# Two transformer layers with attention, retention, convolutional feed-forward and expert routing

A Trainium2 kernel in raw Bass, and a series of changes to it. Each change is traced through the code, then its result is given.

The kernel runs two layers over 256 tokens with one hand-written instruction stream per engine, ordered by counting semaphores. The sync engine streams weights into a three-slot ring, `ring_mem`, and `load` reuses a slot only when the semaphore and count in `used` show that its readers have finished. In the first feed-forward a loop of `NF // 2` iterations loads two halves of `up_slot`, multiplies them into `ps[:, 4 + u]`, lets the scalar engine apply the last convolution tap and the vector engine the two others, and stores the gated product in `yT`. A later loop of `E` iterations loads `win` and `wout` per expert, computes blocks of 64 token slots with `hidden`, `back` and `combine`, and repeats blocks under `pe.If` when an expert has more tokens. Several semaphores are primed with one increment before a loop, so that a wait at `j + 1` or `e + 1` names the completion of the previous iteration.

## The inputs

The reference program's inputs, by name, type and shape:

~~~text
x: float32 [1, 256, 1024]
mix_pre_norm: float32 [1, 1024]
w_in: float32 [1, 1024, 2816]
attn_sinks: float32 [1, 8]
w_out: float32 [1, 1024, 1024]
mix_post_norm: float32 [1, 1024]
ffn_pre_norm: float32 [1, 1024]
w_up: float32 [1, 1024, 5632]
conv_w: float32 [1, 3, 5632]
conv_b: float32 [1, 5632]
w_down: float32 [1, 2816, 1024]
ffn_post_norm: float32 [1, 1024]
ln_in_g_2: float32 [1024]
ln_in_b_2: float32 [1024]
w_in_2: float32 [1, 1024, 5120]
b_gate_2: float32 [1, 2048]
lambda_q1_2: float32 [1, 64]
lambda_k1_2: float32 [1, 64]
lambda_q2_2: float32 [1, 64]
lambda_k2_2: float32 [1, 64]
subln_w_2: float32 [1, 128]
rel_bias_2: float32 [1, 8, 257]
w_branch_a_2: float32 [1, 512, 1024]
w_branch_b_2: float32 [1, 512, 1024]
w_out_2: float32 [1, 1024, 1024]
ln1_g_2: float32 [1, 1024]
ln1_b_2: float32 [1, 1024]
w_router_2: float32 [1, 1024, 32]
b_router_2: float32 [1, 32]
w_exp_in_2: float32 [1, 32, 1024, 2048]
b_exp_in_2: float32 [1, 32, 2048]
w_exp_out_2: float32 [1, 32, 1024, 1024]
b_exp_out_2: float32 [1, 32, 1024]
ln2_g_2: float32 [1, 1024]
ln2_b_2: float32 [1, 1024]
~~~

## The kernel

This version passes the check below. Parts that the changes do not touch are left out, as marked.

~~~python
from contextlib import ExitStack
import numpy as np
import concourse.bass as bass
from concourse import mybir
F32 = mybir.dt.float32
I32 = mybir.dt.int32
U32 = mybir.dt.uint32
ALU = mybir.AluOpType
ACT = mybir.ActivationFunctionType
AX = mybir.AxisListType
P = 128
D = 1024
SEQ = 256
T = SEQ // P
KD = D // P
HEAD = 64
RET_HEADS, RET_DIM = 4, 128
F_UP = 2816
NF = F_UP // P
E = 32
FE = 1024
SLOTS = 64
NB = SEQ // SLOTS
HALF = 512
KEYS = P + 2 * P
NEG = -1e30
RMS_EPS, GN_EPS, LN_EPS = 1e-6, 1e-6, 1e-5
ALPHA = 2.0 ** 0.25
LAM_INIT = 0.8 - 0.6
ALIBI_HEADS, BAND_HEADS = 4, 8
REL = 128
PAD = REL
ROW = PAD + 2 * REL + 1
IDENT, AEYE, FLIP, TRI, ONES, IOTA, OWN, EXPI = 0, 128, 256, 384, 512, 640, 704, 736
STAY = 768
# ... lines 36 to 38 left out
NCOL = 208
def tables():
# ... lines 41 to 71 left out
    for h in range(ALIBI_HEADS):
        slope = 2.0 ** (-8.0 * (h + 1) / ALIBI_HEADS)
        for t, (a, n) in enumerate(((0, P), (P, SEQ))):
            q, k = np.arange(P)[:, None] + P * t, np.arange(n)[None, :]
            alibi[:, h, a:a + n] = np.where(k // 64 <= q // 64, -slope * np.abs(q - k), NEG)
    return {"tab_stay": stay, "tab_mix1": t1, "tab_alibi": alibi}
EVENTS = """
# ... lines 79 to 81 left out
sq_done h_ready cols_ps cols_ready hT_ps hT_act hT_dve
proj_ps proj_act kva_ready
scores_ps biased exps_done probs_ready turn_ps turn_ev pv_ps pv_out
rot_ready inner_ps decay_ready ret_ps ret_ready
mixed_ps post_ready
up0_ps up1_ps aff0 aff1 conv0 conv1 gelu0 gelu1 y0 y1 down_ps
slot_used gates_ready branch_ps merged_ready out_ps
rows_ready logits_ps sel_ready rank_ps counts_ready bias_zeroed residual_ps
win_used wout_used experts_done final_ready out_done
""".split()
BLOCK_EVENTS = "slots_ready gt_src gather_ps gt_ps xT_ready gt_ready gu_ps g_ready sig_ready u_ready gu_ready a_ready aT_ps aT_ready y_ps y_ready combined".split()
def program(nc, ins, out):
    x_dram = ins["x"].rearrange("b (t p) d -> p (b t) d", p=P)
    out_dram = out.rearrange("b (t p) d -> p (b t) d", p=P)
    with ExitStack() as ctx:
        s = {n: ctx.enter_context(nc.semaphore(n)) for n in EVENTS}
        main = {n: ctx.enter_context(nc.semaphore("m_" + n)) for n in BLOCK_EVENTS}
        more = {n: ctx.enter_context(nc.semaphore("x_" + n)) for n in BLOCK_EVENTS}
        win_in = [ctx.enter_context(nc.semaphore(f"win{k}_in")) for k in range(KD)]
        wout_in = [ctx.enter_context(nc.semaphore(f"wout{k}_in")) for k in range(KD)]
        ring_mem = ctx.enter_context(nc.sbuf_tensor("ring_mem", [P, 3 * 4096], F32))
        big_mem = ctx.enter_context(nc.sbuf_tensor("big_mem", [P, KD * 2 * FE + KD * D], F32))
        def sb(name, *shape, dt=F32):
            return ctx.enter_context(nc.sbuf_tensor(name, [P, *shape], dt))
# ... lines 106 to 125 left out
        m1 = carve(big_mem, attn + [
            ("qT", (4, SEQ)), ("kva", (3 * SEQ,)), ("qraw", (T, HALF)), ("kraw", (T, HALF)), ("swap", (T, HALF)),
            ("qrot", (T, HALF)), ("krot", (T, HALF)), ("qrT", (4, SEQ)), ("krT", (4, SEQ)), ("vr", (T, HALF)),
            ("gate", (T, HALF)), ("inner", (RET_HEADS, KEYS)), ("ret", (T, HALF)), ("catT", (KD, SEQ)), ("tab", (TAB1,))])
        ff = carve(big_mem, attn + [("yT", (NF, SEQ)), ("conv", (2, 2, SEQ)), ("gelu", (2, SEQ))])
        m2 = carve(big_mem, attn + [
            ("qaT", (4, SEQ)), ("kaT", (4, SEQ)), ("va", (T, HALF)), ("qbT", (4, SEQ)), ("kbT", (4, SEQ)), ("vb", (T, HALF)),
# ... lines 133 to 155 left out
        rows = sb("rows", ROW)
        stat = sb("stat", 64)
        bn = sb("bn", 32)
        usum = sb("usum", 12, 16)
        lam = sb("lam", 8)
        lg = sb("lg", T, E)
        top = sb("top", T, 8)
        topi = sb("topi", T, 8, dt=U32)
        topf = sb("topf", T, 8)
        sel = sb("sel", T, E)
        gate = sb("gate", T, E)
        pos = sb("pos", T, E)
        posb = sb("posb", T, E, NB)
        ssum = sb("ssum", 8)
        cnt = sb("cnt", E, dt=I32)
        rows_dram = nc.dram_tensor("rows_dram", (BAND_HEADS, ROW), F32).ap()
        ident = stay[:, IDENT:IDENT + P]
        aeye = stay[:, AEYE:AEYE + P]
        tri = stay[:, TRI:TRI + P]
        ones = stay[:, ONES:ONES + P]
        ps = ctx.enter_context(nc.psum_tensor("ps", [P, 8, 512], F32))
        block = ctx.enter_context(nc.Block())
        def both(banks):
            return ps[:, banks:banks + 2, :].rearrange("p a b -> p (a b)")
        UP = 8
        def uses(n):
            return len([i for i in range(n % 3, n + 1, 3) if i != UP])
        used = dict(enumerate([("proj_ps", c) for c in (2, 3, 5, 7, 9, 11)] + [("slot_used", 1), ("mixed_ps", 2), ("up1_ps", NF // 2 + 1)]
                              + [("slot_used", c) for c in range(2, 7)] + [("down_ps", 1)]
                              + [("proj_ps", c) for c in range(16, 36, 2)] + [("branch_ps", KD)] * 2 + [("slot_used", 7)]))
        def landed(eng, n):
            eng.wait_ge(s[f"slot{n % 3}_in"], 16 * uses(n))
        def w_cols(name, c0, n):
            return ins[name][0].rearrange("(k p) n -> p k n", p=P)[:, :, c0:c0 + n]
        def w_rows(name, k0, k):
            return ins[name][0].rearrange("(k p) n -> p k n", p=P)[:, k0:k0 + k, :]
        mix1_cols = [(0, 512), (512, 256), (768, 512), (1280, 512), (1792, 512), (2304, 512)]
        win_x = ins["w_exp_in_2"].rearrange("l e (k p) n -> (l e) k p n", p=P)
        wout_x = ins["w_exp_out_2"].rearrange("l e (k p) n -> (l e) k p n", p=P)
        @block.sync
        def _(sp):
            def load(n, src):
                if n >= 3:
                    sp.wait_ge(s[used[n - 3][0]], used[n - 3][1])
                kind = rows4 if src.shape[1] <= 4 else cols8
                dst = kind[n % 3][:, :src.shape[1], :src.shape[2]]
                sp.dma_start(dst, src).then_inc(s[f"slot{n % 3}_in"], 16)
            sp.dma_start(x[:], x_dram).then_inc(s["x_in"], 16)
            for n, (c0, w) in enumerate(mix1_cols):
                load(n, w_cols("w_in", c0, w))
            for n in range(2):
                load(6 + n, w_cols("w_out", HALF * n, HALF))
            w_up = ins["w_up"][0].rearrange("(k p) (g f) -> p k g f", p=P, g=2)
            sp.wait_ge(s[used[UP - 3][0]], used[UP - 3][1])
            with sp.Fori(0, NF // 2) as j:
                for u in range(2):
                    sp.wait_ge(s[f"up{u}_ps"], j + 1)
                    for g in range(2):
                        sp.dma_start(up_slot[u][:, :, g, :], w_up[:, :, g, bass.ds(2 * P * j + P * u, P)]).then_inc(s[f"up{u}_in"], 16)
            for c in range(6):
                load(9 + c, w_rows("w_down", 4 * c, min(4, NF - 4 * c)))
                if c == 1:
                    sp.dma_start(m2["alibi"], ins["tab_alibi"]).then_inc(s["tab2_in"], 16)
                    sp.wait_ge(s["rows_out"], 16)
                    src = rows_dram[:, :].rearrange("h r -> (h r)")
                    toep = bass.AP(src.tensor, 1, [[1, P], [ROW, BAND_HEADS], [1, SEQ]])
                    sp.dma_start(toep_flipped, toep).then_inc(s["toep_in"], 16)
            for c in range(10):
                load(15 + c, w_cols("w_in_2", HALF * c, HALF))
                if c == 2:
                    sp.wait_ge(s["h_ready"], 3)
                    for i, name in enumerate(("ln1_g_2", "ln1_b_2", "ln2_g_2", "ln2_b_2")):
                        sp.dma_start(bc[:, i, :], ins[name].partition_broadcast(P).rearrange("p a d -> p (a d)")).then_inc(s["ln12_in"], 16)
            load(25, w_rows("w_branch_a_2", 0, 4))
            load(26, w_rows("w_branch_b_2", 0, 4))
            for n in range(2):
                load(27 + n, w_cols("w_out_2", HALF * n, HALF))
            sp.wait_ge(s["merged_ready"], KD)
            with sp.Fori(0, E) as e:
                sp.wait_ge(s["win_used"], e + 1)
                for k in range(KD):
                    sp.dma_start(win[:, k, :], win_x[e, k]).then_inc(win_in[k], 16)
                sp.wait_ge(s["wout_used"], e + 1)
                for k in range(KD):
                    sp.dma_start(wout[:, k, :], wout_x[e, k]).then_inc(wout_in[k], 16)
            for t in range(T):
                sp.wait_ge(s["final_ready"], t + 1)
                sp.dma_start(out_dram[:, t, :], h[:, t, :]).then_inc(s["out_done"], 16)
            sp.wait_ge(s["out_done"], 16 * T)
        @block.gpsimd
        def _(pool):
            pool.wait_ge(s["rows_in"], 16)
            nc.gpsimd.tensor_copy(rows[0:BAND_HEADS, 0:PAD], rows[0:BAND_HEADS, PAD:PAD + 1].broadcast_to([BAND_HEADS, PAD])).then_inc(s["rows_ready"], 1)
            pool.wait_ge(s["out_ps"], T)
            nc.gpsimd.memset(moe["bias"], 0.0).then_inc(s["bias_zeroed"], 1)
        @block.tensor
        def _(pe):
            mm = nc.tensor.matmul
            def to_hT(n, src):
                pe.wait_ge(s["h_ready"], n + 1)
                for k in range(KD):
                    for t in range(T):
                        last = nc.tensor.transpose(ps[:, k // 2, 256 * (k % 2) + P * t:256 * (k % 2) + P * (t + 1)],
                                                   src[:, t, P * k:P * (k + 1)], ident)
                    if k % 2:
                        last.then_inc(s["hT_ps"], 1)
                pe.wait_ge(s["hT_act"], 4 * (n + 1))
                pe.wait_ge(s["hT_dve"], 4 * (n + 1))
            def proj_T(n, bank, w_of, waits):
                landed(pe, n)
                pe.wait_ge(s["proj_act"], waits)
                for c in range(4):
                    for k in range(KD):
                        last = mm(ps[:, bank + c // 2, 256 * (c % 2):256 * (c % 2) + SEQ], w_of(k, c), hT[:, k, :],
                                  start=(k == 0), stop=(k == KD - 1))
                    if c % 2:
                        last.then_inc(s["proj_ps"], 1)
            def proj_tok(n, bank, waits):
                landed(pe, n)
                pe.wait_ge(s["proj_act"], waits)
                for t in range(T):
                    for k in range(KD):
                        last = mm(ps[:, bank + t, :], hT[:, k, P * t:P * (t + 1)], cols8[n % 3][:, k, :], start=(k == 0), stop=(k == KD - 1))
                    last.then_inc(s["proj_ps"], 1)
            def scores(u):
                b = 4 + 2 * (u % 2)
# ... lines 282 to 294 left out
            def turn(u):
                b = 4 + 2 * (u % 2)
                pe.wait_ge(s["probs_ready"], u + 1)
                for m in range(1 if 4 <= u < 8 else 2):
                    for c in range(3):
                        last = nc.tensor.transpose(ps[:, b + m, P * c:P * (c + 1)],
                                                   m1["score"][:, u % 2, KEYS * m + P * c:KEYS * m + P * (c + 1)], ident)
                last.then_inc(s["turn_ps"], 1)
# ... lines 303 to 325 left out
            def attend(j, lo, hi):
                if lo <= j - 2 < hi:
                    weigh(j - 2)
                if lo <= j - 1 < hi:
                    turn(j - 1)
                if lo <= j < hi:
                    scores(j)
# ... lines 333 to 337 left out
            def w_tile(n):
                return lambda k, c: cols8[n % 3][:, k, P * c:P * (c + 1)]
# ... lines 340 to 346 left out
            for t in range(T):
                for k in range(KD):
                    last = mm(ps[:, 3, P * t:P * (t + 1)], hT[:, k, P * t:P * (t + 1)], cols8[1][:, k, P:2 * P],
                              start=(k == 0), stop=(k == KD - 1))
            last.then_inc(s["proj_ps"], 1)
            pe.wait_ge(s["proj_act"], 2)
            pe.wait_ge(s["kva_ready"], 1)
# ... lines 354 to 362 left out
            def rot_T(n, src, need):
                pe.wait_ge(s["rot_ready"], n + 1)
                pe.wait_ge(s["proj_act"], need)
                for hd in range(RET_HEADS):
                    for t in range(T):
                        last = nc.tensor.transpose(ps[:, 2 + hd // 2, 256 * (hd % 2) + P * t:256 * (hd % 2) + P * (t + 1)],
                                                   src[:, t, P * hd:P * (hd + 1)], ident)
                last.then_inc(s["proj_ps"], 1)
            rot_T(0, m1["qrot"], 6)
            attend(5, 0, 4)
# ... lines 373 to 384 left out
                pe.wait_ge(s["decay_ready"], r + 1)
                for m in range(2):
                    hd = 2 * r + m
                    v = [m1["vr"][:, t, P * hd:P * (hd + 1)] for t in range(T)]
                    w = m1["inner"][:, hd, :]
                    mm(ps[:, b, P * m:P * (m + 1)], w[:, 0:P], v[0], start=True, stop=True)
                    mm(ps[:, b, SEQ + P * m:SEQ + P * (m + 1)], w[:, P:SEQ], v[0], start=True, stop=False)
                    last = mm(ps[:, b, SEQ + P * m:SEQ + P * (m + 1)], w[:, SEQ:KEYS], v[1], start=False, stop=True)
                last.then_inc(s["ret_ps"], 1)
            pe.wait_ge(s["ret_ready"], 2)
            for hd in range(RET_HEADS):
                for t in range(T):
                    last = nc.tensor.transpose(ps[:, hd // 2, 256 * (hd % 2) + P * t:256 * (hd % 2) + P * (t + 1)],
                                               m1["ret"][:, t, P * hd:P * (hd + 1)], ident)
            last.then_inc(s["proj_ps"], 1)
            pe.wait_ge(s["proj_act"], 13)
            for n in range(2):
                landed(pe, 6 + n)
                for t in range(T):
                    for k in range(KD):
                        last = mm(ps[:, 2 - 2 * t + n, :], m1["catT"][:, k, P * t:P * (t + 1)], cols8[(6 + n) % 3][:, k, :],
                                  start=(k == 0), stop=(k == KD - 1))
                    if n == 1:
                        last.then_inc(s["mixed_ps"], 1)
                if n == 0:
                    last.then_inc(s["slot_used"], 1)
            to_hT(1, h)
            for u in range(2):
                pe.sem_inc(s[f"up{u}_ps"], 1)
            with pe.Fori(0, NF // 2) as j:
                for u in range(2):
                    pe.wait_ge(s[f"up{u}_in"], 32 * j + 32)
                    pe.wait_ge(s[f"conv{u}"], j + 1)
                    for g in range(2):
                        for k in range(KD):
                            last = mm(ps[:, 4 + u, SEQ * g:SEQ * (g + 1)], up_slot[u][:, k, g, :], hT[:, k, :], start=(k == 0), stop=(k == KD - 1))
                    last.then_inc(s[f"up{u}_ps"], 1)
            pe.wait_ge(s["y0"], NF // 2 + 1)
            pe.wait_ge(s["y1"], NF // 2 + 1)
            for c in range(6):
                landed(pe, 9 + c)
                for k in range(4 * c, min(4 * c + 4, NF)):
                    for t in range(T):
                        for n in range(2):
                            last = mm(ps[:, 2 * t + n, :], ff["yT"][:, k, P * t:P * (t + 1)], rows4[(9 + c) % 3][:, k % 4, HALF * n:HALF * (n + 1)],
                                      start=(k == 0), stop=(k == NF - 1))
                last.then_inc(s["slot_used" if c < 5 else "down_ps"], 1)
            pe.wait_ge(s["toep_in"], 16)
            for i in range(4):
                last = mm(ps[:, 4 + i, :], stay[:, FLIP:FLIP + P], toep_flipped[:, 2 * i:2 * i + 2, :], start=True, stop=True)
            last.then_inc(s["toep_ps"], 1)
            to_hT(2, h)
            proj_T(15, 0, w_tile(15), 13)
            proj_T(16, 2, w_tile(16), 13)
            pe.wait_ge(s["proj_act"], 17)
            pe.wait_ge(s["toep_ready"], 1)
            attend(4, 4, 12)
            proj_tok(17, 0, 15)
            attend(5, 4, 12)
            proj_T(18, 2, w_tile(18), 17)
            pe.wait_ge(s["proj_act"], 19)
            attend(6, 4, 12)
            proj_T(19, 0, w_tile(19), 19)
            attend(7, 4, 12)
            proj_tok(20, 2, 21)
            pe.wait_ge(s["proj_act"], 23)
# ... lines 451 to 462 left out
            for hd in range(4):
                for t in range(T):
                    last = nc.tensor.transpose(ps[:, hd // 2, 256 * (hd % 2) + P * t:256 * (hd % 2) + P * (t + 1)],
                                               m2["oD"][:, t, P * hd:P * (hd + 1)], ident)
            last.then_inc(s["proj_ps"], 1)
            attend(13, 4, 12)
            pe.wait_ge(s["proj_act"], 34)
# ... lines 470 to 472 left out
            for m in range(KD):
                if m >= 2:
                    pe.wait_ge(s["merged_ready"], m - 1)
                for i, (src, n) in enumerate(((m2["oaT"], 25), (m2["obT"], 26))):
                    for k in range(4):
                        last = mm(ps[:, 2 + m % 2, SEQ * i:SEQ * (i + 1)], rows4[n % 3][:, k, P * m:P * (m + 1)], src[:, k, :],
# ... lines 479 to 481 left out
            for n in range(2):
# ... lines 483 to 489 left out
                if n == 0:
                    last.then_inc(s["slot_used"], 1)
            to_hT(3, h1)
            pe.wait_ge(s["router_in"], 16)
# ... lines 494 to 528 left out
                            last = mm(ps[SLOTS * c:SLOTS * (c + 1), 4 + f, :], moe["xT"][:, k, :], win[:, k, col:col + HALF],
                                      start=False, stop=(k == KD - 1))
                last.then_inc(ev["gu_ps"], 1)
                pe.wait_ge(ev["gt_ready"], n)
                pe.wait_ge(ev["a_ready"], n)
                for c in range(4):
                    last = nc.tensor.transpose(ps[:, 7, P * c:P * (c + 1)], moe["a"][:, P * c:P * (c + 1)], ident)
                last.then_inc(ev["aT_ps"], 1)
                pe.wait_ge(ev["aT_ready"], n)
            def back(ev, n, b, fresh):
                aT = moe["aT"][:, b, :].rearrange("p (c z m) -> p c z m", c=4, z=2)
                for c in range(2):
                    mm(ps[SLOTS * c:SLOTS * (c + 1), 4, :], moe["own"], moe["bias"][:, 2 * FE + HALF * c:2 * FE + HALF * (c + 1)], start=True, stop=False)
                for k in range(KD):
                    if fresh is not None:
                        pe.wait_ge(wout_in[k], fresh)
                    for c in range(2):
                        last = mm(ps[SLOTS * c:SLOTS * (c + 1), 4, :], aT[:, k % 4, k // 4, :], wout[:, k, HALF * c:HALF * (c + 1)],
                                  start=False, stop=(k == KD - 1))
                last.then_inc(ev["y_ps"], 1)
            def combine(ev, n, b):
                pe.wait_ge(ev["y_ready"], n)
                for t in range(T):
                    for c in range(2):
                        r = slice(SLOTS * c, SLOTS * (c + 1))
                        last = mm(ps[:, 2 * t + c, :], moe["GT"][r, b, P * t:P * (t + 1)], moe["y"][r, :], start=False, stop=False, skip_group_check=True)
                last.then_inc(ev["combined"], 1)
            pe.sem_inc(s["win_used"], 1)
            pe.sem_inc(s["wout_used"], 1)
            pe.wait_ge(s["counts_ready"], 1)
            pe.wait_ge(s["bias_in"], 32)
            more_hidden = pe.alloc_register("pe_more_hidden")
            more_back = pe.alloc_register("pe_more_back")
            pe.reg_mov(more_hidden, 0)
            pe.reg_mov(more_back, 0)
            with pe.Fori(0, E) as e:
                count = pe.value_load(cnt[0:1, bass.ds(e, 1)], min_val=0, max_val=SEQ)
                hidden(main, e + 1, 0, 16 * e + 16)
                for b in range(1, NB):
                    with pe.If(count > SLOTS * b):
                        pe.reg_add(more_hidden, more_hidden, 1)
                        hidden(more, pe.snap(more_hidden, min_val=1, max_val=E * NB), b, None)
                pe.sem_inc(s["win_used"], 1)
                back(main, e + 1, 0, 16 * e + 16)
                combine(main, e + 1, 0)
                for b in range(1, NB):
                    with pe.If(count > SLOTS * b):
                        pe.reg_add(more_back, more_back, 1)
                        n = pe.snap(more_back, min_val=1, max_val=E * NB)
                        back(more, n, b, None)
                        combine(more, n, b)
                pe.sem_inc(s["wout_used"], 1)
            pe.drain().then_inc(s["experts_done"], 1)
        @block.scalar
        def _(act):
            run = nc.scalar.activation
            act.dma_start(stay[:], ins["tab_stay"]).then_inc(s["tab_stay_in"], 16)
            cw = ins["conv_w"][0].rearrange("w (f p) -> (w f) p", p=P)
            act.dma_start(stage[0:88, 0, :], cw[0:88]).then_inc(s["cols_in"], 16)
            act.dma_start(stage[PRE1:PRE1 + 8, 0, :], ins["mix_pre_norm"][0].rearrange("(f p) -> f p", p=P)).then_inc(s["cols_in"], 16)
            act.dma_start(stage[PRE2:PRE2 + 8, 0, :], ins["ffn_pre_norm"][0].rearrange("(f p) -> f p", p=P)).then_inc(s["cols_in"], 16)
            act.dma_start(stage[BGATE:BGATE + 16, 0, :], ins["b_gate_2"][0].rearrange("(f p) -> f p", p=P)).then_inc(s["cols_in"], 16)
            act.dma_start(stage[0:44, 1, :], cw[88:132]).then_inc(s["cols_in"], 16)
            act.dma_start(stage[44:88, 1, :], ins["conv_b"][0].rearrange("(f p) -> f p", p=P)).then_inc(s["cols_in"], 16)
            act.dma_start(m1["tab"], ins["tab_mix1"]).then_inc(s["tab1_in"], 16)
            act.dma_start(sinks[:], ins["attn_sinks"].partition_broadcast(P).rearrange("p a d -> p (a d)")).then_inc(s["small_in"], 16)
            for i, name in enumerate(("lambda_q1_2", "lambda_k1_2", "lambda_q2_2", "lambda_k2_2")):
                act.dma_start(lamv[:, i, :], ins[name].partition_broadcast(P).rearrange("p a d -> p (a d)")).then_inc(s["small_in"], 16)
            act.dma_start(subw[:], ins["subln_w_2"].partition_broadcast(P).rearrange("p a d -> p (a d)")).then_inc(s["small_in"], 16)
            act.dma_start(brow[:], ins["b_router_2"].partition_broadcast(P).rearrange("p a d -> p (a d)")).then_inc(s["small_in"], 16)
            for i, name in enumerate(("mix_post_norm", "ffn_post_norm")):
                act.dma_start(bc[:, i, :], ins[name].partition_broadcast(P).rearrange("p a d -> p (a d)")).then_inc(s["small_in"], 16)
            for i, name in enumerate(("ln_in_g_2", "ln_in_b_2")):
                act.dma_start(bc[:, 2 + i, :], ins[name].partition_broadcast(P)).then_inc(s["small_in"], 16)
            act.dma_start(router[:], ins["w_router_2"][0].rearrange("(k p) e -> p k e", p=P)).then_inc(s["router_in"], 16)
            act.dma_start(rows[0:BAND_HEADS, PAD:ROW], ins["rel_bias_2"][0]).then_inc(s["rows_in"], 16)
            roots = [0]
            def root(place):
                roots[0] += 1
                act.wait_ge(s["square_ready"], roots[0])
                run(place, place, ACT.Sqrt).then_inc(s["root_ready"], 1)
            def norm_roots():
                for t in range(T):
                    root(bn[:, 16 * t + 13:16 * t + 14])
            def squares(src, n):
                for t in range(T):
                    last = run(h[:, t, :], src(t), ACT.Square, accum_out=stat[:, 2 * n + t:2 * n + t + 1])
                    last.then_inc(s["sq_done"], 1)
                root(stat[:, 2 * n:2 * n + 2])
            def act_hT(n, scale):
                for k in (0, 1, 4, 5):
                    act.wait_ge(s["hT_ps"], 4 * n + k // 2 + 1)
                    sc = 1.0 if scale is None else cols[:, scale + k:scale + k + 1]
                    run(hT[:, k, :], ps[:, k // 2, SEQ * (k % 2):SEQ * (k % 2 + 1)], ACT.Copy, scale=sc).then_inc(s["hT_act"], 1)
            def copied(n, dst, src):
                act.wait_ge(s["proj_ps"], n)
                run(dst, src, ACT.Copy).then_inc(s["proj_act"], 1)
            def exps(u):
                act.wait_ge(s["biased"], u + 1)
                for m in range(2):
                    for t in range(T):
                        a, n = KEYS * m + P * t, P * (t + 1)
                        sc = m1["score"][:, u % 2, a:a + n]
                        c = 2 * m + t
                        last = run(sc, sc, ACT.Exp, bias=usum[:, u, 4 + c:5 + c], accum_out=usum[:, u, 8 + c:9 + c])
                if u < 4:
                    last = run(usum[:, u, 0:4], usum[:, u, 0:4], ACT.Exp)
                last.then_inc(s["exps_done"], 1)
            def turned(u):
                act.wait_ge(s["turn_ps"], u + 1)
                b, maps = 4 + 2 * (u % 2), 1 if 4 <= u < 8 else 2
                run(m1["turned"][:, u % 2, 0:KEYS * maps].rearrange("p (m c) -> p m c", m=maps), ps[:, b:b + maps, 0:KEYS], ACT.Copy).then_inc(s["turn_ev"], 1)
# ... lines 641 to 651 left out
            def attend(j, lo, hi):
                if lo <= j - 2 < hi:
                    values(j - 2)
                if lo <= j - 1 < hi:
                    turned(j - 1)
                if lo <= j < hi:
                    exps(j)
            def two(buf, a):
                return buf[:, a:a + 2, :].rearrange("p a b -> p (a b)")
# ... lines 661 to 671 left out
            attend(1, 0, 4)
            for t in range(T):
                copied(6 + t, m1["kraw"][:, t, :], ps[:, 2 + t, :])
            attend(2, 0, 4)
            for t in range(T):
                copied(8 + t, m1["vr"][:, t, :], ps[:, t, :])
            attend(3, 0, 4)
            for t in range(T):
                act.wait_ge(s["proj_ps"], 10 + t)
                run(m1["gate"][:, t, :], ps[:, t, :], ACT.Silu).then_inc(s["proj_act"], 1)
            attend(4, 0, 4)
            copied(12, m1["qrT"].rearrange("p a b -> p (a b)"), both(2))
            attend(5, 0, 4)
            copied(13, m1["krT"].rearrange("p a b -> p (a b)"), both(2))
            for r in range(2):
                root(stat[:, 17 + 8 * r:24 + 8 * r:2])
            copied(14, m1["catT"][:, 4:8, :].rearrange("p a b -> p (a b)"), both(0))
            for t in range(T):
                act.wait_ge(s["mixed_ps"], t + 1)
                run(h[:, t, :], both(2 - 2 * t), ACT.Square, accum_out=stat[:, 2 + t:3 + t]).then_inc(s["sq_done"], 1)
            for t in range(T):
                root(stat[:, 2 + t:3 + t])
            act.wait_ge(s["post_ready"], 2)
            squares(lambda t: x[:, t, :], 2)
            act_hT(1, PRE2)
            with act.Fori(0, NF // 2) as j:
                for u in range(2):
                    act.wait_ge(s[f"up{u}_ps"], j + 2)
                    act.wait_ge(s[f"y{u}"], j + 1)
                    for g in range(2):
                        f = 2 * j + u + NF * g
                        last = run(ff["conv"][:, u, g, :], ps[:, 4 + u, SEQ * g:SEQ * (g + 1)], ACT.Identity,
                                   bias=cols[:, bass.ds(CBIAS + f, 1)], scale=cols[:, bass.ds(TAP2 + f, 1)])
                    last.then_inc(s[f"aff{u}"], 1)
                for u in range(2):
                    act.wait_ge(s[f"conv{u}"], j + 2)
                    run(ff["gelu"][:, u, :], ff["conv"][:, u, 0, :], ACT.Gelu_apprx_tanh).then_inc(s[f"gelu{u}"], 1)
            for t in range(T):
                act.wait_ge(s["down_ps"], 1)
                run(h[:, t, :], both(2 * t), ACT.Square, accum_out=stat[:, 6 + t:7 + t]).then_inc(s["sq_done"], 1)
            for t in range(T):
                root(stat[:, 6 + t:7 + t])
            act.wait_ge(s["toep_ps"], 1)
            run(m2["toep"].rearrange("p h k -> p (h k)"), ps[:, 4:8, :].rearrange("p a b -> p (a b)"), ACT.Copy).then_inc(s["toep_ready"], 1)
            norm_roots()
            act_hT(2, None)
            def chunk(n, dst):
                copied(n, dst(0), ps_of(n, 0))
                copied(n + 1, dst(1), ps_of(n, 1))
            def ps_of(n, i):
                return ps[:, (0 if (n - 15) // 2 % 2 == 0 else 2) + i, :]
            def gates(n, g):
                for i in range(2):
                    act.wait_ge(s["proj_ps"], n + i)
                    for c in range(2):
                        f = 4 * g + 2 * i + c
                        last = run(m2["gateT"][:, f, :], ps_of(n, i)[:, SEQ * c:SEQ * (c + 1)], ACT.Identity, bias=cols[:, BGATE + f:BGATE + f + 1])
                    last.then_inc(s["proj_act"], 1)
            chunk(15, lambda i: two(m2["qaT"], 2 * i))
            chunk(17, lambda i: two(m2["kaT"], 2 * i))
            act.wait_ge(s["own_dve"], 1)
            run(lam[:, 2:4], lam[:, 0:2], ACT.Exp).then_inc(s["own_act"], 1)
            attend(4, 4, 12)
# ... lines 735 to 764 left out
            def hidden(ev, n, b):
                act.wait_ge(ev["gather_ps"], n)
                run(moe["xT"].rearrange("p k m -> p (k m)"), ps[:, 6, :], ACT.Copy).then_inc(ev["xT_ready"], 1)
                act.wait_ge(ev["gt_ps"], n)
                run(moe["GT"][:, b, :], ps[:, 7, 0:SEQ], ACT.Copy).then_inc(ev["gt_ready"], 1)
                act.wait_ge(ev["g_ready"], n)
                run(moe["sig"], moe["g"], ACT.Sigmoid, scale=1.702).then_inc(ev["sig_ready"], 1)
                act.wait_ge(ev["aT_ps"], n)
                run(moe["aT"][:, b, :], ps[:, 7, :], ACT.Copy).then_inc(ev["aT_ready"], 1)
# ... lines 774 to 786 left out
        def _(dve):
            v = nc.vector
            chain = ctx.enter_context(nc.semaphore("dve_chain"))
            links, powers = [0], [0]
            def link(ins_):
                links[0] += 1
                ins_.then_inc(chain, 1)
                dve.wait_ge(chain, links[0])
            def dve_hT(n, scale):
                for k in (2, 3, 6, 7):
                    dve.wait_ge(s["hT_ps"], 4 * n + k // 2 + 1)
                    src = ps[:, k // 2, SEQ * (k % 2):SEQ * (k % 2 + 1)]
                    if scale is None:
                        v.tensor_copy(hT[:, k, :], src).then_inc(s["hT_dve"], 1)
                    else:
                        v.tensor_scalar(hT[:, k, :], src, cols[:, scale + k:scale + k + 1], None, ALU.mult).then_inc(s["hT_dve"], 1)
            def power(dst, src, scale, eps):
                powers[0] += 1
                v.tensor_scalar(dst, src, scale, eps, ALU.mult, ALU.add).then_inc(s["square_ready"], 1)
                dve.wait_ge(s["root_ready"], powers[0])
                link(v.reciprocal(dst, dst))
            def rms_h(n, sq):
                dve.wait_ge(s["sq_done"], sq)
                r = stat[:, 2 * n:2 * n + 2]
                power(r, r, 1.0 / D, RMS_EPS)
                for t in range(T):
                    last = v.tensor_scalar(h[:, t, :], x[:, t, :], stat[:, 2 * n + t:2 * n + t + 1], None, ALU.mult)
                last.then_inc(s["h_ready"], 1)
            def add_normed(n, sq, banks, vec):
                for t in range(T):
                    dve.wait_ge(s["sq_done"], sq + t)
                    r = stat[:, 2 * n + t:2 * n + t + 1]
                    power(r, r, 1.0 / D, RMS_EPS)
                    link(v.scalar_tensor_tensor(h[:, t, :], both(banks(t)), r, bc[:, vec, :], ALU.mult, ALU.mult))
                    v.tensor_tensor(x[:, t, :], x[:, t, :], h[:, t, :], ALU.add).then_inc(s["post_ready"], 1)
# ... lines 822 to 834 left out
            def softmax(u):
# ... lines 836 to 861 left out
                if 4 <= u < 8:
                    link(v.tensor_scalar(us[:, 3, 1, :], us[:, 3, 1, :], lam[:, 4:5], None, ALU.mult))
                    for t, (a, z) in enumerate(halves):
                        link(v.tensor_scalar(sc[:, 1, a:z], sc[:, 1, a:z], us[:, 3, 1, t:t + 1], None, ALU.mult))
                        last = v.scalar_tensor_tensor(sc[:, 0, a:z], sc[:, 0, a:z], us[:, 3, 0, t:t + 1], sc[:, 1, a:z], ALU.mult, ALU.subtract)
                else:
                    for t, (a, z) in enumerate(halves):
                        last = v.tensor_tensor(sc[:, :, a:z], sc[:, :, a:z], us[:, 3, :, t:t + 1].broadcast_to([P, 2, z - a]), ALU.mult)
                last.then_inc(s["probs_ready"], 1)
            def diff_out(u):
                hd, b = u - 4, 4 + 2 * (u % 2)
                dve.wait_ge(s["sq_done"], 8 + 2 * hd + 2)
                r = stat[:, 32 + 2 * hd:34 + 2 * hd]
                power(r, r, 1.0 / P, LN_EPS)
                for t in range(T):
                    last = v.scalar_tensor_tensor(m2["oD"][:, t, P * hd:P * (hd + 1)], ps[:, b, P * t:P * (t + 1)], r[:, t:t + 1], subw[:], ALU.mult, ALU.mult)
                last.then_inc(s["pv_out"], 1)
            def attend(j, lo, hi):
                if lo <= j - 2 < hi and 4 <= j - 2 < 8:
                    diff_out(j - 2)
                if lo <= j < hi:
                    softmax(j)
# ... lines 884 to 888 left out
            dve_hT(0, PRE1)
            dve.wait_ge(s["proj_ps"], 3)
            v.tensor_copy(m1["kva"], both(2)[:, 0:3 * SEQ]).then_inc(s["kva_ready"], 1)
            dve.wait_ge(s["tab1_in"], 16)
# ... lines 893 to 912 left out
            rotate(m1["kraw"], m1["krot"], ROTK, 6)
            attend(3, 0, 4)
            for r in range(2):
                b = 4 + 2 * r
                dve.wait_ge(s["inner_ps"], r + 1)
                dec = m1["tab"][:, DECAY:DECAY + RET_HEADS * KEYS].rearrange("p (h c) -> p h c", h=RET_HEADS)
                v.tensor_tensor(m1["inner"][:, 2 * r:2 * r + 2, :], ps[:, b:b + 2, 0:KEYS], dec[:, 2 * r:2 * r + 2, :], ALU.mult).then_inc(s["decay_ready"], 1)
            dve.wait_ge(s["proj_act"], 10)
            for r in range(2):
                b = 4 + 2 * r
                dve.wait_ge(s["ret_ps"], r + 1)
                for i in range(4):
                    link(v.bn_stats(bn[:, 6 * i:6 * i + 6], ps[:, b, P * i:P * (i + 1)]))
                mv = stat[:, 16 + 8 * r:24 + 8 * r]
                for i in range(4):
                    link(v.bn_aggr(mv[:, 2 * i:2 * i + 2], bn[:, 6 * i:6 * i + 6]))
                power(mv[:, 1:8:2], mv[:, 1:8:2], 1.0, GN_EPS)
                for i in range(4):
                    t, m = i // 2, i % 2
                    last = v.tensor_scalar(m1["ret"][:, t, P * (2 * r + m):P * (2 * r + m + 1)], ps[:, b, P * i:P * (i + 1)],
                                           mv[:, 2 * i:2 * i + 1], mv[:, 2 * i + 1:2 * i + 2], ALU.subtract, ALU.mult)
                link(last)
                w = slice(SEQ * r, SEQ * (r + 1))
                v.tensor_tensor(m1["ret"][:, :, w], m1["ret"][:, :, w], m1["gate"][:, :, w], ALU.mult).then_inc(s["ret_ready"], 1)
            add_normed(1, 3, lambda t: 2 - 2 * t, 0)
            rms_h(2, 6)
            dve_hT(1, PRE2)
            for u in range(2):
                dve.sem_inc(s[f"conv{u}"], 1)
                dve.sem_inc(s[f"y{u}"], 1)
            fchain = ctx.enter_context(nc.semaphore("first_tap"))
            with dve.Fori(0, NF // 2) as j:
                for u in range(2):
                    dve.wait_ge(s[f"aff{u}"], j + 1)
                    for i, tap in ((1, TAP1), (2, TAP0)):
                        for g in range(2):
                            f = 2 * j + u + NF * g
                            c = ff["conv"][:, u, g, i:SEQ]
                            last = v.scalar_tensor_tensor(c, ps[:, 4 + u, SEQ * g:SEQ * (g + 1) - i], cols[:, bass.ds(tap + f, 1)], c, ALU.mult, ALU.add)
                        if i == 1:
                            last.then_inc(fchain, 1)
                            dve.wait_ge(fchain, 2 * j + u + 1)
                    last.then_inc(s[f"conv{u}"], 1)
                for u in range(2):
                    dve.wait_ge(s[f"gelu{u}"], j + 1)
                    v.tensor_tensor(ff["yT"][:, bass.ds(2 * j + u, 1), :].rearrange("p a b -> p (a b)"), ff["gelu"][:, u, :], ff["conv"][:, u, 1, :], ALU.mult).then_inc(s[f"y{u}"], 1)
            add_normed(3, 7, lambda t: 2 * t, 1)
            dve.wait_ge(s["post_ready"], 4)
            layer_norm(h, lambda t: x[:, t, :], 2, 3, s["h_ready"], False)
            dve_hT(2, None)
            for i in range(2):
                link(v.tensor_tensor(lamv[:, 2 * i, :], lamv[:, 2 * i, :], lamv[:, 2 * i + 1, :], ALU.mult))
                last = v.tensor_reduce(lam[:, i:i + 1], lamv[:, 2 * i, :], AX.X, ALU.add)
            last.then_inc(s["own_dve"], 1)
            v.tensor_scalar(subw[:], subw[:], 1.0 - LAM_INIT, None, ALU.mult)
            dve.wait_ge(s["own_act"], 1)
            link(v.tensor_tensor(lam[:, 4:5], lam[:, 2:3], lam[:, 3:4], ALU.subtract))
# ... lines 970 to 996 left out
            for t in range(T):
                link(v.tensor_scalar(sel[:, t, :], expi, topf[:, t, 0:1], None, ALU.is_equal))
                for c in range(1, 4):
                    link(v.scalar_tensor_tensor(sel[:, t, :], expi, topf[:, t, c:c + 1], sel[:, t, :], ALU.is_equal, ALU.add))
            dve.sem_inc(s["sel_ready"], 1)
            dve.wait_ge(s["own_act"], 3)
            link(v.tensor_tensor(gate[:], gate[:], sel[:], ALU.mult))
# ... lines 1004 to 1031 left out
            def back(ev, n):
                dve.wait_ge(ev["y_ps"], n)
                v.tensor_copy(moe["y"], ps[:, 4, :]).then_inc(ev["y_ready"], 1)
# ... lines 1035 to 1054 left out
_INS = ["x", "mix_pre_norm", "w_in", "attn_sinks", "w_out", "mix_post_norm", "ffn_pre_norm", "w_up", "conv_w", "conv_b",
# ... lines 1056 to 1058 left out
def kernel(**inputs):
# ... lines 1060 to 1064 left out
    for name, a in list(given.items()) + list(tables().items()):
        arrays["in_" + name] = a
        ins[name] = nc.dram_tensor("in_" + name, a.shape, F32, kind="ExternalInput").ap()
    out = nc.dram_tensor("out_x", (1, SEQ, D), F32, kind="ExternalOutput").ap()
# ... lines 1069 to 1072 left out
~~~

## The check

Each version is built for the chip and then run in the instruction-level simulator with its race detector on. The run must end, and the outputs must be finite and agree with the reference within bounds. A version can fail by a data race (a PSUM bank conflict among them), a semaphore race, a deadlock, NaN or inf, wrong values, a read of memory that it has not written, or a refusal by the build. The simulator fills memory that was never written with NaN and refuses most reads of bytes that still belong to an earlier tile.

## Change 1, to the kernel above

This one passes the check and is taken as given; some later changes start from it.

~~~diff
--- before.py
+++ after.py
@@ -180,7 +180,7 @@
         UP = 8
         def uses(n):
             return len([i for i in range(n % 3, n + 1, 3) if i != UP])
-        used = dict(enumerate([("proj_ps", c) for c in (2, 3, 5, 7, 9, 11)] + [("slot_used", 1), ("mixed_ps", 2), ("up1_ps", NF // 2 + 1)]
+        used = dict(enumerate([("proj_ps", c) for c in (2, 3, 5, 7, 9, 11)] + [("slot_used", 1), ("mixed_ps", 2), ("up1_ps", NF // 2)]
                               + [("slot_used", c) for c in range(2, 7)] + [("down_ps", 1)]
                               + [("proj_ps", c) for c in range(16, 36, 2)] + [("branch_ps", KD)] * 2 + [("slot_used", 7)]))
         def landed(eng, n):
@@ -209,7 +209,7 @@
             sp.wait_ge(s[used[UP - 3][0]], used[UP - 3][1])
             with sp.Fori(0, NF // 2) as j:
                 for u in range(2):
-                    sp.wait_ge(s[f"up{u}_ps"], j + 1)
+                    sp.wait_ge(s[f"up{u}_ps"], j)
                     for g in range(2):
                         sp.dma_start(up_slot[u][:, :, g, :], w_up[:, :, g, bass.ds(2 * P * j + P * u, P)]).then_inc(s[f"up{u}_in"], 16)
             for c in range(6):
@@ -232,10 +232,10 @@
                 load(27 + n, w_cols("w_out_2", HALF * n, HALF))
             sp.wait_ge(s["merged_ready"], KD)
             with sp.Fori(0, E) as e:
-                sp.wait_ge(s["win_used"], e + 1)
+                sp.wait_ge(s["win_used"], e)
                 for k in range(KD):
                     sp.dma_start(win[:, k, :], win_x[e, k]).then_inc(win_in[k], 16)
-                sp.wait_ge(s["wout_used"], e + 1)
+                sp.wait_ge(s["wout_used"], e)
                 for k in range(KD):
                     sp.dma_start(wout[:, k, :], wout_x[e, k]).then_inc(wout_in[k], 16)
             for t in range(T):
@@ -409,18 +409,16 @@
                 if n == 0:
                     last.then_inc(s["slot_used"], 1)
             to_hT(1, h)
-            for u in range(2):
-                pe.sem_inc(s[f"up{u}_ps"], 1)
             with pe.Fori(0, NF // 2) as j:
                 for u in range(2):
                     pe.wait_ge(s[f"up{u}_in"], 32 * j + 32)
-                    pe.wait_ge(s[f"conv{u}"], j + 1)
+                    pe.wait_ge(s[f"conv{u}"], j)
                     for g in range(2):
                         for k in range(KD):
                             last = mm(ps[:, 4 + u, SEQ * g:SEQ * (g + 1)], up_slot[u][:, k, g, :], hT[:, k, :], start=(k == 0), stop=(k == KD - 1))
                     last.then_inc(s[f"up{u}_ps"], 1)
-            pe.wait_ge(s["y0"], NF // 2 + 1)
-            pe.wait_ge(s["y1"], NF // 2 + 1)
+            pe.wait_ge(s["y0"], NF // 2)
+            pe.wait_ge(s["y1"], NF // 2)
             for c in range(6):
                 landed(pe, 9 + c)
                 for k in range(4 * c, min(4 * c + 4, NF)):
@@ -553,8 +551,6 @@
                         r = slice(SLOTS * c, SLOTS * (c + 1))
                         last = mm(ps[:, 2 * t + c, :], moe["GT"][r, b, P * t:P * (t + 1)], moe["y"][r, :], start=False, stop=False, skip_group_check=True)
                 last.then_inc(ev["combined"], 1)
-            pe.sem_inc(s["win_used"], 1)
-            pe.sem_inc(s["wout_used"], 1)
             pe.wait_ge(s["counts_ready"], 1)
             pe.wait_ge(s["bias_in"], 32)
             more_hidden = pe.alloc_register("pe_more_hidden")
@@ -577,7 +573,7 @@
                         n = pe.snap(more_back, min_val=1, max_val=E * NB)
                         back(more, n, b, None)
                         combine(more, n, b)
-                pe.sem_inc(s["wout_used"], 1)
+                pe.drain().then_inc(s["wout_used"], 1)
             pe.drain().then_inc(s["experts_done"], 1)
         @block.scalar
         def _(act):
@@ -696,15 +692,15 @@
             act_hT(1, PRE2)
             with act.Fori(0, NF // 2) as j:
                 for u in range(2):
-                    act.wait_ge(s[f"up{u}_ps"], j + 2)
-                    act.wait_ge(s[f"y{u}"], j + 1)
+                    act.wait_ge(s[f"up{u}_ps"], j + 1)
+                    act.wait_ge(s[f"y{u}"], j)
                     for g in range(2):
                         f = 2 * j + u + NF * g
                         last = run(ff["conv"][:, u, g, :], ps[:, 4 + u, SEQ * g:SEQ * (g + 1)], ACT.Identity,
                                    bias=cols[:, bass.ds(CBIAS + f, 1)], scale=cols[:, bass.ds(TAP2 + f, 1)])
                     last.then_inc(s[f"aff{u}"], 1)
                 for u in range(2):
-                    act.wait_ge(s[f"conv{u}"], j + 2)
+                    act.wait_ge(s[f"conv{u}"], j + 1)
                     run(ff["gelu"][:, u, :], ff["conv"][:, u, 0, :], ACT.Gelu_apprx_tanh).then_inc(s[f"gelu{u}"], 1)
             for t in range(T):
                 act.wait_ge(s["down_ps"], 1)
@@ -937,9 +933,6 @@
             add_normed(1, 3, lambda t: 2 - 2 * t, 0)
             rms_h(2, 6)
             dve_hT(1, PRE2)
-            for u in range(2):
-                dve.sem_inc(s[f"conv{u}"], 1)
-                dve.sem_inc(s[f"y{u}"], 1)
             fchain = ctx.enter_context(nc.semaphore("first_tap"))
             with dve.Fori(0, NF // 2) as j:
                 for u in range(2):
~~~

## Change 2, on top of change 1

~~~diff
--- before.py
+++ after.py
@@ -180,7 +180,7 @@
         UP = 8
         def uses(n):
             return len([i for i in range(n % 3, n + 1, 3) if i != UP])
-        used = dict(enumerate([("proj_ps", c) for c in (2, 3, 5, 7, 9, 11)] + [("slot_used", 1), ("mixed_ps", 2), ("up1_ps", NF // 2)]
+        used = dict(enumerate([("proj_ps", c) for c in (2, 3, 5, 7, 9, 11)] + [("slot_used", 1), ("mixed_ps", 2), ("up1_ps", NF // 2 + 1)]
                               + [("slot_used", c) for c in range(2, 7)] + [("down_ps", 1)]
                               + [("proj_ps", c) for c in range(16, 36, 2)] + [("branch_ps", KD)] * 2 + [("slot_used", 7)]))
         def landed(eng, n):
@@ -209,7 +209,7 @@
             sp.wait_ge(s[used[UP - 3][0]], used[UP - 3][1])
             with sp.Fori(0, NF // 2) as j:
                 for u in range(2):
-                    sp.wait_ge(s[f"up{u}_ps"], j)
+                    sp.wait_ge(s[f"up{u}_ps"], j + 1)
                     for g in range(2):
                         sp.dma_start(up_slot[u][:, :, g, :], w_up[:, :, g, bass.ds(2 * P * j + P * u, P)]).then_inc(s[f"up{u}_in"], 16)
             for c in range(6):
@@ -409,6 +409,8 @@
                 if n == 0:
                     last.then_inc(s["slot_used"], 1)
             to_hT(1, h)
+            for u in range(2):
+                pe.sem_inc(s[f"up{u}_ps"], 1)
             with pe.Fori(0, NF // 2) as j:
                 for u in range(2):
                     pe.wait_ge(s[f"up{u}_in"], 32 * j + 32)
@@ -573,7 +575,7 @@
                         n = pe.snap(more_back, min_val=1, max_val=E * NB)
                         back(more, n, b, None)
                         combine(more, n, b)
-                pe.drain().then_inc(s["wout_used"], 1)
+                pe.sem_inc(s["wout_used"], 1)
             pe.drain().then_inc(s["experts_done"], 1)
         @block.scalar
         def _(act):
@@ -700,7 +702,7 @@
                                    bias=cols[:, bass.ds(CBIAS + f, 1)], scale=cols[:, bass.ds(TAP2 + f, 1)])
                     last.then_inc(s[f"aff{u}"], 1)
                 for u in range(2):
-                    act.wait_ge(s[f"conv{u}"], j + 1)
+                    act.wait_ge(s[f"conv{u}"], j + 2)
                     run(ff["gelu"][:, u, :], ff["conv"][:, u, 0, :], ACT.Gelu_apprx_tanh).then_inc(s[f"gelu{u}"], 1)
             for t in range(T):
                 act.wait_ge(s["down_ps"], 1)
@@ -933,6 +935,9 @@
             add_normed(1, 3, lambda t: 2 - 2 * t, 0)
             rms_h(2, 6)
             dve_hT(1, PRE2)
+            for u in range(2):
+                dve.sem_inc(s[f"conv{u}"], 1)
+                dve.sem_inc(s[f"y{u}"], 1)
             fchain = ctx.enter_context(nc.semaphore("first_tap"))
             with dve.Fori(0, NF // 2) as j:
                 for u in range(2):
~~~

The change restores the priming of `up{u}_ps`, `conv{u}` and `y{u}`, raises some of their waits by one, and signals `wout_used` by `pe.sem_inc`. Two things are to be checked: whether the scalar engine's `up{u}_ps` wait at `j + 1` implies that iteration's matmuls have finished, and whether the tensor engine's `conv{u}` wait at `j` protects `ps[:, 4 + u]` from early overwriting.

The tensor engine executes `pe.sem_inc(s[f"up{u}_ps"], 1)` for both u after `to_hT(1, h)`, before its loop. The scalar engine keeps `act.wait_ge(s[f"up{u}_ps"], j + 1)`, so at j = 0 the priming alone meets it; its `y{u}` wait is for 0. It then applies `ACT.Identity` to `ps[:, 4 + u]`. The matmuls that should fill that bank need `up{u}_in` at 32, and the sync engine issues those loads only after the same priming meets its own wait. Nothing makes the scalar engine wait for them.

Bank 4 holds retention output in all 512 columns, so u = 0 reads stale values. In bank 5 `turn` filled three blocks of P, 384 columns, while u = 1 reads 512. The activation reads PSUM before its producer has written it.

`pe.wait_ge(s[f"conv{u}"], j)` also counts a priming: at j = 1 its 1 is met before iteration 0's taps have read the bank. That second fault lies at j = 1, after the read at j = 0.

Verdict: it reads memory that it has not written, or goes out of bounds.

Result: the version read memory that it had not written, or went out of bounds.

~~~text
RuntimeError: Attempt to read data for psum tensor ps (id: 1) accessed memory that's partially uninitialized
~~~

## Change 3, to the kernel above

~~~diff
--- before.py
+++ after.py
@@ -209,7 +209,7 @@
             sp.wait_ge(s[used[UP - 3][0]], used[UP - 3][1])
             with sp.Fori(0, NF // 2) as j:
                 for u in range(2):
-                    sp.wait_ge(s[f"up{u}_ps"], j + 1)
+                    sp.wait_ge(s[f"up{u}_ps"], j)
                     for g in range(2):
                         sp.dma_start(up_slot[u][:, :, g, :], w_up[:, :, g, bass.ds(2 * P * j + P * u, P)]).then_inc(s[f"up{u}_in"], 16)
             for c in range(6):
~~~

The change lowers the sync engine's wait on `up{u}_ps` in the up-projection loop from `j + 1` to `j`, leaving the priming increments as they are. Two things are to be checked: whether the loads at iteration 0 find the ring slot under `up_slot` free of earlier readers, and whether each later load into `up_slot[u]` follows the matmuls that read its previous contents.

The sync engine enters the loop after `sp.wait_ge(s[used[UP - 3][0]], used[UP - 3][1])`. With `UP = 8` this is `used[5]`, `("proj_ps", 11)`, and loads 5 and 8 both fall on slot 2. Count 11 closes the gate projection, whose two halves the scalar engine takes at `10 + t`. The loads at j = 0, now waiting for 0, find the slot free of readers.

For later loads, `up{u}_ps` receives 1 from `pe.sem_inc(s[f"up{u}_ps"], 1)` before the tensor engine's loop and 1 per iteration on the last matmul. Having j iterations finished therefore means a count of j + 1. At j = 1 the wait is for 1, which the priming supplies with zero matmul groups done. The priming also precedes `pe.wait_ge(s[f"up{u}_in"], 32 * j + 32)`, so it does not show that the first load has landed.

The j = 1 load into `up_slot[0][:, :, 0, :]` thus writes the same `ring_mem` bytes as the j = 0 load with no completion wait between them. Issue order on the queue does not order those writes, and iteration 0's matmuls are unprotected too.

Verdict: it fails with a data race.

Result: the version failed with a data race.

~~~text
RaceCondition: Single-core race (core 0)
WRITE(ring_mem) without proper synchronization with prior op WRITE(ring_mem) that updates up0_in to 16, but this WRITE only waited on up0_in >= 0. Both are SDMA packets (numbered per (queue, engine) ring, over the whole run, in the order their producers registered them): prior is packets on HWDGE queue of SP (qSPDynamicHW) engines 0,1,2,3,4,5,6,7,8,9,10,11,12,13,14,15 (#9 on engine 0); current is packets on HWDGE queue of SP (qSPDynamicHW) engines 0,1,2,3,4,5,6,7,8,9,10,11,12,13,14,15 (#13 on engine 0): same ring (engine 0), but no packet from #9 up to (not including) #13 carries DMB or WB, an [cut]
[cut]
~~~

## Change 4, on top of change 1

~~~diff
--- before.py
+++ after.py
@@ -573,7 +573,7 @@
                         n = pe.snap(more_back, min_val=1, max_val=E * NB)
                         back(more, n, b, None)
                         combine(more, n, b)
-                pe.drain().then_inc(s["wout_used"], 1)
+                pe.sem_inc(s["wout_used"], 1)
             pe.drain().then_inc(s["experts_done"], 1)
         @block.scalar
         def _(act):
~~~

The change signals `wout_used` at the end of each expert iteration with `pe.sem_inc` in place of an increment attached to a drain. Two things are to be checked: whether every matmul of `back` that reads `wout` has completed when `wout_used` rises, on the conditional path too, and whether the combine matmuls still in flight at that point read nothing that the released loads overwrite.

`back` issues 8 × 2 matmuls that read `wout` and ends with `last.then_inc(ev["y_ps"], 1)`. The vector engine waits for that count before `v.tensor_copy(moe["y"], ps[:, 4, :]).then_inc(ev["y_ready"], 1)`, and `combine` opens with `pe.wait_ge(ev["y_ready"], n)`. The Trainium skill (PSUM — Partial Sum Buffer) says a sequencer increment waits only for dispatch of earlier instructions, but that wait stands ahead of `pe.sem_inc(s["wout_used"], 1)` in the stream. Matmuls complete in program order, so passing it means the block's `wout` reads are over. Under `pe.If`, `back(more, n, b, None)` and `combine(more, n, b)` use the same n; an untaken branch reads nothing.

The matmuls still in flight belong to `combine`. They read `moe["GT"]` and `moe["y"]` and write banks 0 to 3. The count releases only the next expert's `wout[:, k, :]` loads, since the `win` loads after them wait on `win_used`. `moe["y"]` is written, and `GT` held, between one block's `back` and the next block's reads of the same `wout`, so neither occupies its bytes.

Verdict: it passes the check.

Result: the version passed the check.

## Change 5, on top of change 1

~~~diff
--- before.py
+++ after.py
@@ -700,7 +700,7 @@
                                    bias=cols[:, bass.ds(CBIAS + f, 1)], scale=cols[:, bass.ds(TAP2 + f, 1)])
                     last.then_inc(s[f"aff{u}"], 1)
                 for u in range(2):
-                    act.wait_ge(s[f"conv{u}"], j + 1)
+                    act.wait_ge(s[f"conv{u}"], j + 2)
                     run(ff["gelu"][:, u, :], ff["conv"][:, u, 0, :], ACT.Gelu_apprx_tanh).then_inc(s[f"gelu{u}"], 1)
             for t in range(T):
                 act.wait_ge(s["down_ps"], 1)
@@ -933,6 +933,9 @@
             add_normed(1, 3, lambda t: 2 - 2 * t, 0)
             rms_h(2, 6)
             dve_hT(1, PRE2)
+            for u in range(2):
+                dve.sem_inc(s[f"conv{u}"], 1)
+                dve.sem_inc(s[f"y{u}"], 1)
             fchain = ctx.enter_context(nc.semaphore("first_tap"))
             with dve.Fori(0, NF // 2) as j:
                 for u in range(2):
~~~

The change primes `conv{u}` and `y{u}` once on the vector engine before the up-projection loop and raises the scalar engine's `conv{u}` wait to `j + 2`. Two things are to be checked: whether the tensor engine's `conv{u}` wait at `j` keeps `ps[:, 4 + u]` intact until its readers finish, and whether its `y0` and `y1` waits at `NF // 2` imply a complete `yT`.

The vector engine now adds 1 to `conv{u}` before its loop and 1 on the last of four taps that read `ps[:, 4 + u]` in each iteration. The tensor engine still executes `pe.wait_ge(s[f"conv{u}"], j)`, so at j = 1 the priming alone meets it. Its other wait, `up0_in` at 64, depends on loads released when `up0_ps` reaches 1, the end of iteration 0's matmuls. No tap is in that path.

Iteration 1's first matmul therefore writes bank 4 with nothing ordering it after iteration 0's taps, among them the final g = 1 tap, which reads columns 256 to 509. The Trainium skill (PSUM — Partial Sum Buffer) says two engines on one bank and quadrant at once collide, and the read can return wrong data.

`y0` and `y1` also start at 1, so the waits at `NF // 2` = 11 are met after ten products each, with the eleventh missing from `yT`. That second fault lies after the loop; the bank 4 conflict arises at j = 1.

Verdict: it fails with a data race.

Result: the version failed with a data race.

~~~text
PsumBankConflict: PSUM bank conflict (core 0): PE WRITE(ps) and the earlier DVE READ(ps) both use PSUM bank 4, partitions 0-31, and nothing orders them: the earlier instruction is DVE instruction #118 and engine PE is only synchronized with DVE instructions through #114. Two engines may not access one 2048-byte PSUM bank within the same 32-partition quadrant at the same time, reads included and whether or not their bytes overlap (here partitions 0-127 on DVE and 0-127 on PE): the bank is one single-ported RAM per partition and the hardware does not arbitrate. On trn2 the NEFF runs to completion and NRT reports TRAINIUM_NC_ERROR_TYPE_PSUM_COLLISION (NRT_EXEC_COMPLETED_WITH_ERR, code 1004), a colliding read can return corrupted data and a colliding Activation or DVE write is mostly dropped; measured for every pairing of a PE write, an Activation read or write and a DVE read or write in one block, clean across quadrants and across banks. Order the two with a semaphore wait, or put them on different banks. (neuron-cc's scheduler fences such pairs, in a pass concourse does not run; Tile serializes the accesses to each PSUM bank.)
[cut]
~~~
